# A change to a kernel

A Trainium2 kernel in raw Bass. Each change is traced through the code before it is run; then its result is given, and at the end why.

## The inputs

From the reference program:

~~~python
D_MODEL = 1024
BATCH = 1
SEQ = 256
DEPTH = 2
N_A = DEPTH // 2
N_B = DEPTH - N_A
Q_BLOCK = 128
RMS_EPS = 1e-6
FOX_HEADS = 16
FOX_HEAD_DIM = D_MODEL // FOX_HEADS
FOX_WIDTH = FOX_HEADS * FOX_HEAD_DIM
MLA_HEADS = 16
MLA_NOPE = 64
MLA_ROPE = 32
MLA_V = 64
KV_RANK = 4 * MLA_V
Q_RANK = 12 * MLA_V
ROPE_THETA = 10000.0
D_FF = ((8 * D_MODEL // 3 + 255) // 256) * 256
DEPTH_2 = 1
CHUNK = 64
N_MEM = 256
EPS = 1e-6
SB_HEADS = 8
SB_HEAD_DIM = 64
SB_WIDTH = SB_HEADS * SB_HEAD_DIM
SB_Q_BLOCK = 128
GDN_HEADS = 4
GDN_HEAD_DIM = 128
GDN_WIDTH = GDN_HEADS * GDN_HEAD_DIM
CONV_WIDTH = 4
X_HEADS = 4
X_HEAD_DIM = D_MODEL // X_HEADS
PEER_HEADS = 8
PEER_KEYS = 128
PEER_EXPERTS = PEER_KEYS * PEER_KEYS
PEER_TOPK = 16
PEER_QDIM = 256
PEER_TOKEN_BLOCK = 128
IN_SPLIT_SIZES = (SB_WIDTH, SB_WIDTH, SB_WIDTH, GDN_WIDTH, GDN_WIDTH, GDN_WIDTH, GDN_WIDTH,
                  GDN_HEADS, GDN_HEADS, D_MODEL, D_MODEL)
_drawn_inputs = setup_inputs
def setup_inputs(seed=0):
    out = dict(first_inputs(seed))
    for name, value in second_inputs(seed + 1).items():
        if name != "x":
            out[name + "_2"] = value
    return out
def setup_inputs(seed=0):
    import zlib
    import numpy as np
    out = dict(_drawn_inputs(seed))
    spreads = {}
    factors = {'kv_norm': 4.293,
     'ckv_norm': 3.917,
     'cq_norm': 5.163,
     'gdn_norm_g_2': 4.373,
     'g_cross_2': 6.994,
     'g_mem_2': 6.084,
     'g_final_2': 8.03,
     'g_peer_2': 8.0}
    for name, (base, spread) in spreads.items():
        noise = np.random.default_rng([zlib.crc32(name.encode()), seed]).standard_normal(out[name].shape)
        drawn = base * np.exp(spread * noise) if base else spread * noise
        out[name] = __import__('jax').numpy.asarray(drawn.astype(out[name].dtype))
    for name, factor in factors.items():
        out[name] = (out[name] * factor).astype(out[name].dtype)
    return out
~~~

## The kernel

This version passes the check below. Parts that the changes do not touch are left out, as marked.

~~~python
from contextlib import ExitStack, contextmanager
import numpy as np
import concourse.bass as bass
from concourse import mybir
F32, F32R, U32, I32 = mybir.dt.float32, mybir.dt.float32r, mybir.dt.uint32, mybir.dt.int32
ALU, ACT = mybir.AluOpType, mybir.ActivationFunctionType
AX = mybir.AxisListType.X
ds = bass.ds
P = 128
NT = 2
S = NT * P
D = 1024
KC = D // P
DFF = 2816
FB = DFF // P
EPS = 1e-6
NEG = -1e30
TWO_PI = 6.283185307179586
PAIRS = 8
KVR, QR, ROPE, NOPE = 256, 768, 32, 64
SBW, GH, XD = 512, 4, 256
TOPK, PH = 16, 8
# ... lines 23 to 74 left out
    def add(self, sem, n=1):
        if self.i is None:
            self.base[sem] = self.base.get(sem, 0) + n
        else:
            self.local[sem] = self.local.get(sem, 0) + n
    def due(self, sem):
        fixed = self.base.get(sem, 0) + self.local.get(sem, 0)
        per = self.per.get(sem.name, 0) if self.i is not None else 0
        return self.i * per + fixed if per else fixed
    def next(self, sem, n=1):
        self.add(sem, n)
        return self.due(sem)
    @contextmanager
    def loop(self, label, n):
        key = f"{self.name}:{label}"
        self.per = self.per_iter.get(key, {})
        with self.eng.Fori(0, n) as i:
            self.i = i
            yield i
        found = {s.name: k for s, k in self.local.items()}
        self.per_iter[key] = found
        for s, k in self.local.items():
            self.base[s] = self.base.get(s, 0) + n * k
        self.local, self.i, self.per = {}, None, {}
def program(nc, a, out, per_iter):
    with ExitStack() as ctx:
# ... lines 101 to 103 left out
        def sem(name):
            if name not in sems:
                sems[name] = ctx.enter_context(nc.semaphore(name))
            return sems[name]
# ... lines 108 to 115 left out
        ps = ctx.enter_context(nc.psum_tensor("ps", [P, 8, 512], F32))
        CT = sb("CT", [P, NCONST])
        SLOT, SLOTR = zip(*(twin(f"SLOT{s}", [P, 4096]) for s in range(4)))
        H = sb("H", [P, NT, D])
        XS = sb("XS", [P, NT, D])
        XT, XTR = twin("XT", [P, KC, S])
        XT2, XT2R = twin("XT2", [P, KC, S])
        V = sb("V", [P, NT, D])
        OT, OTR = twin("OT", [P, KC, S])
# ... lines 125 to 127 left out
        SS = sb("SS", [P, 16])
        RS = sb("RS", [P, 16])
        BF = sb("BF", [P, 16])
        SM = sb("SM", [P, 64])
        def const(name, rows=P):
# ... lines 133 to 135 left out
        def arena(off, *shape, parts=P):
            n = int(np.prod(shape))
            v = AR[0:parts, off:off + n]
            assert off + n <= 18200, (off, n)
            if len(shape) == 1:
                return v
            names = "abcde"[:len(shape)]
            return v.rearrange(f"p ({' '.join(names)}) -> p {' '.join(names)}", **{m: k for m, k in zip(names, shape)})
        def halves(off, *shape):
            return view(ARH[:, off:off + int(np.prod(shape))], *shape)
        def view(x, *shape):
            names = "abcde"[:len(shape)]
            return x.rearrange(f"p ({' '.join(names)}) -> p {' '.join(names)}", **{m: k for m, k in zip(names, shape)})
# ... lines 149 to 154 left out
        XHL = (XTR, XT2R)
# ... lines 156 to 165 left out
        WPAD = view(SLOT[3][:, 2 * D:2 * D + KC * P], KC, P)
# ... lines 167 to 179 left out
        SQ = arena(6180, 8, S)
# ... lines 181 to 191 left out
        ST = arena(17444, 512)
# ... lines 193 to 206 stand in the diff
        CAND, CANDR = arena(1984, NT, 256), arena(2496, NT, 256)
# ... lines 208 to 223 left out
        SMALL = sb("SMALL", [P, 128])
        GSM, AEXP, GDNG = SMALL[:, 0:8], SMALL[:, 8:12], SMALL[:, 12:13]
        GZ, GL, GG = (view(SMALL[:, 16 + 8 * n_:24 + 8 * n_], NT, 4) for n_ in range(3))
# ... lines 227 to 230 left out
        full = {r: [sem(f"full_{r}{b}") for b in range(8)] for r in "va"}
        free = {r: [sem(f"free_{r}{b}") for b in range(8)] for r in "va"}
        here = [sem(f"slot_here{s}") for s in range(4)]
        used = [sem(f"slot_used{s}") for s in range(4)]
        raw_here = [sem(f"raw_here{s}") for s in range(4)]
        split = [sem("pair_split"), sem("pair_split"), sem("split2"), sem("split3")]
# ... lines 237 to 250 left out
        def columns(x, g):
            return view(x[:], KC, 512)[:, :, g % 2 * S:g % 2 * S + S]
# ... lines 253 to 261 left out
        def gcol(name, k, n):
            o = g_at[name] + k
            return GCOL[:, o:o + n]
        def rows(w, c0, c1):
            return w[:, c0:c1].rearrange("(k p) n -> p k n", p=P)
        x_in, mem_in = a["x"][0].rearrange("(t p) d -> p t d", p=P), a["mem_2"][0].rearrange("(t p) d -> p t d", p=P)
# ... lines 268 to 270 left out
        w_uv = a["w_uv"].rearrange("(k p) h d -> p k (h d)", p=P)
# ... lines 272 to 282 left out
        def _(sp):
            T = Tally(sp, "sp", per_iter)
            def fill(s, *pairs, arrival=here):
                sp.wait_ge(used[s], T.due(used[s]))
                for dst, src in pairs:
                    sp.dma_start(dst, src).then_inc(arrival[s], 16)
                T.add(used[s])
            def slot(s, *shape):
                return view(SLOT[s][:, 0:int(np.prod(shape))], *shape)
# ... lines 292 to 301 left out
            def dyn(w, off, n=P):
                return w[:, ds(off, n)].rearrange("(k p) n -> p k n", p=P)
# ... lines 304 to 317 stand in the diff
                r0 = g_at[name]
                sp.dma_start(SLOT[0][r0:r0 + src.shape[0], 0:P], src).then_inc(here[0], 16)
            T.add(used[0])
            fill(2, (slot(2, KC, 512), rows(fw, 2048, 2560)))
            sp.dma_start(WF[:], rows(fw, 3072, 3088)).then_inc(sem("wf_here"), 16)
# ... lines 323 to 330 left out
            sp.wait_ge(sem("cumt_ready"), 1)
            sp.wait_ge(sem("pads_ready"), 1)
            sp.dma_start(KT[64:80, 0, :], CUMT).then_inc(sem("negcum_here"), 16)
            sp.dma_start(KT[0:16, 1, :], CUMT).then_inc(sem("negcum_here"), 16)
# ... lines 335 to 352 stand in the diff
                fill(1, (slot(1, 2, P), src))
            queries(0, rows(w_uq, 0, 2 * P))
# ... lines 355 to 371 stand in the diff
            sp.wait_ge(used[0], T.due(used[0]))
            fill(0, (slot(0, KC, 8), rows(w_in, 3584, 3592)))
            for k_, name in enumerate(("gdn_a_log_2", "gdn_dt_bias_2")):
                sp.dma_start(GSM[:, 4 * k_:4 * k_ + 4], a[name].to_broadcast([P, 4])).then_inc(sem("gsm_here"), 16)
            sp.dma_start(GDNG, a["gdn_norm_g_2"].rearrange("o d -> d o")).then_inc(sem("gsm_here"), 16)
            for n_, s_ in enumerate((3, 2, 3, 2)):
                fill(s_, (slot(s_, KC, 512), rows(w_in, 3592 + 512 * n_, 4104 + 512 * n_)))
# ... lines 379 to 394 stand in the diff
                fill(1, (SUBK[:], a["subkeys_turned"][:, ds(h * 2, 2), :]))
            sp.wait_ge(used[1], T.due(used[1]))
# ... lines 397 to 409 left out
        def _(pe):
            T = Tally(pe, "pe", per_iter)
            pending = []
            def first(ins):
                if pending:
                    ins.then_inc(pending.pop(0), 1)
            def take(*banks):
                for b in banks:
                    pe.wait_ge(free["v"][b], T.due(free["v"][b]))
                    pe.wait_ge(free["a"][b], T.due(free["a"][b]))
            evacuated = take
            def release(s):
                pending.append(used[s])
# ... lines 423 to 426 left out
            def group(outp, pairs):
                pairs = list(pairs)
                for n_, (l, r) in enumerate(pairs):
                    m = pe.matmul(outp, l, r, start=(n_ == 0), stop=(n_ == len(pairs) - 1))
                    if n_ < len(pairs) - 1:
                        first(m)
                return m
            def tr(outp, src):
                return pe.transpose(outp, src, IDENT)
            def slot(s, *shape):
                return view(SLOT[s][:, 0:int(np.prod(shape))], *shape)
# ... lines 438 to 556 left out
            def thirds(l, r):
                return [(l(0), r(0)), (l(0), r(1)), (l(1), r(0))]
            def grown_group(outp, parts):
                for k, pairs in enumerate(parts):
                    if k % 2 == 0:
                        evacuated(k // 2)
# ... lines 563 to 568 stand in the diff
                assert not pending
                def blocks(start=False, stop=False):
# ... lines 571 to 694 left out
# ... lines 695 to 701 stand in the diff
# ... lines 702 to 786 left out
            for t in range(NT):
# ... lines 788 to 794 stand in the diff
                take(6 + t)
                grown_group(ps[:, 6 + t, :], [[(cols(XT, t, k), slot(2, KC, 512)[:, k, :])] for k in range(KC)]).then_inc(full["v"][6 + t], 1)
# ... lines 797 to 1018 left out
# ... lines 1019 to 1025 stand in the diff
                T.add(free["a"][b])
            def cross_scores(t, h):
# ... lines 1028 to 1030 left out
                m = group(ps[:, b, h % 2 * S:h % 2 * S + S], ((cols(QALL, t, 2 * h + c), KALL[:, 2 * h + c, :]) for c in range(2)))
                if h % 2 == 1:
# ... lines 1033 to 1039 stand in the diff
                w = (lambda k: V_HIGH[2 * c + k // 4][:, k % 4, :], lambda k: low_of(c, KC, 512)[:, k, :])
                group(ps[:, b, :], sum((thirds(lambda h: cols(XMHL[h], t, k), lambda h: w[h](k)) for k in range(KC)), [])).then_inc(full["v"][b], 1)
                T.add(free["v"][b])
# ... lines 1043 to 1074 left out
            for c in range(2):
# ... lines 1076 to 1094 stand in the diff
                if g % 2 == 1:
                    release(2 + g // 2)
            for h in range(D // XD):
# ... lines 1098 to 1113 stand in the diff
            take(4)
# ... lines 1115 to 1228 left out
        def _(act):
# ... lines 1230 to 1232 left out
            def signal(name):
                spare.append(len(spare) % 64)
                act.copy(ASCR[:, spare[-1]:spare[-1] + 1], CT[:, 0:1]).then_inc(sem(name) if isinstance(name, str) else name, 1)
            def root(n=NT):
                act.wait_ge(sem("rms_ready"), T.next(sem("rms_ready")))
                act.activation(RS[:, 0:n], RS[:, 0:n], ACT.Sqrt).then_inc(sem("rstd_ready"), 1)
# ... lines 1239 to 1263 left out
                act.copy(WGU[:, b, 0].rearrange("p g k n -> p (g k n)"), SLOT[b][:, 0:2 * KC * P]).then_inc(sem("high_ready"), 1)
# ... lines 1265 to 1267 left out
                act.copy(WDN[:, b, 0, :], SLOT[2 + b][:, 0:D]).then_inc(sem("high_ready"), 1)
# ... lines 1269 to 1272 left out
            def high_norm(dst, name):
                for g in range(4):
                    act.wait_ge(full["a"][g], T.next(full["a"][g]))
# ... lines 1276 to 1286 stand in the diff
                    for b in range(2):
# ... lines 1288 to 1294 left out
                for t in range(NT):
                    for c in range(2):
                        act.wait_ge(sem("grown"), T.next(sem("grown")))
                        m = act.activation(XS[:, t, c * 512:(c + 1) * 512], H[:, t, c * 512:(c + 1) * 512], ACT.Square,
                                           accum_out=SS[:, 10 + NT * c + t:11 + NT * c + t])
                m.then_inc(sem("squared"), 1)
# ... lines 1301 to 1305 left out
            act.copy(WFH, WF[:]).then_inc(sem("norm_high"), 1)
# ... lines 1307 to 1318 left out
            def fox_turned(i):
                act.wait_ge(full["a"][7], T.next(full["a"][7]))
                act.copy(OTHL[0][:, i, :], ps[:, 7, 0:S]).then_inc(sem("ot_high"), 1)
            act.wait_ge(sem("pads_ready"), 1)
            fox_copy(0)
            for i in range(PAIRS):
# ... lines 1325 to 1336 stand in the diff
                    m = act.activation(XT[:, k, :], ps[:, g, k % 2 * S:k % 2 * S + S], ACT.Copy, scale=gcol("attn1", k, 1))
# ... lines 1338 to 1357 left out
                act.copy(Q_HIGH[s], view(SLOT[s][:, 0:6 * 2 * P], 6, 2 * P)).then_inc(sem("high_ready"), 1)
# ... lines 1359 to 1364 left out
                m.then_inc(sem("norm_high"), 1)
# ... lines 1366 to 1389 left out
            ot_copy(PAIRS - 2)
# ... lines 1391 to 1397 stand in the diff
                    act.activation(PR[:, hh, 0:384], PR[:, hh, 0:384], ACT.Exp, scale=-1.0).then_inc(chain, 1)
# ... lines 1399 to 1418 left out
            def gate_out(n_, b):
# ... lines 1420 to 1442 stand in the diff
                for h in range(GH):
# ... lines 1444 to 1456 left out
            for lev in range(1, 6):
                for t in range(NT):
                    act.wait_ge(full["a"][t], T.next(full["a"][t]))
                    act.copy(PP[:, t, :], ps[:, t, :]).then_inc(free["a"][t], 1)
                if lev > 2:
                    gate_out(lev + 1, 6 + (lev - 1) % 2)
            signal("gt_ready")
# ... lines 1464 to 1493 stand in the diff
            def cross_exp(t):
# ... lines 1495 to 1502 left out
            def turned_copy(t):
                for b in range(2):
                    act.wait_ge(full["a"][b], T.next(full["a"][b]))
                    act.copy(PTALL[:, t, 4 * b:4 * b + 4, :], view(ps[:, b, :], 4, P)).then_inc(free["a"][b], 1)
            def cross_out(t):
# ... lines 1508 to 1531 stand in the diff
            cross_out(0)
            turned_copy(1)
            def root_of(t):
                act.wait_ge(sem("rms_ready"), T.next(sem("rms_ready")))
                act.activation(RS[:, t:t + 1], RS[:, t:t + 1], ACT.Sqrt).then_inc(sem("rstd_ready"), 1)
# ... lines 1537 to 1576 left out
            m.then_inc(sem("squared"), 1)
            act.wait_ge(sem("rms_ready"), T.next(sem("rms_ready")))
# ... lines 1579 to 1583 left out
        def _(pool):
# ... lines 1585 to 1589 left out
            def quarter(s, g, low=False):
                if g == 0 or low and g == 2:
                    pool.wait_ge(here[s], T.next(here[s], 16))
                ks = slice(2 * g, 2 * g + 2)
# ... lines 1594 to 1597 left out
                pool.tensor_copy(HIGH[s][:, ks, :], raw).then_inc(sem("pool_high"), 1)
                pool.wait_ge(sem("pool_high"), T.next(sem("pool_high")))
# ... lines 1600 to 1605 left out
            for n_ in range(PAIRS):
                p = n_ % 2
                pool.wait_ge(here[p], T.next(here[p], 32))
# ... lines 1609 to 1614 stand in the diff
                for j in range(RING):
                    if j == LATE and first:
# ... lines 1617 to 1623 left out
        def _(dve):
            T = Tally(dve, "dve", per_iter)
            chain = sem("dve_chain")
            TT, TS, STT = dve.tensor_tensor, dve.tensor_scalar, dve.scalar_tensor_tensor
# ... lines 1628 to 1633 left out
                dve.reciprocal(RS[:, 0:n], RS[:, 0:n]).then_inc(sem("rms_ready"), 1)
                dve.wait_ge(sem("rstd_ready"), T.next(sem("rstd_ready")))
            spare = []
            def signal(name):
                spare.append(34 + len(spare) % 24)
                dve.tensor_copy(SM[:, spare[-1]:spare[-1] + 1], SM[:, 33:34]).then_inc(sem(name), 1)
# ... lines 1640 to 1648 left out
            def scale_rows(dst, src, w):
                for c0 in range(0, w, 512):
                    part = slice(c0, min(c0 + 512, w))
                    for t in range(NT):
                        m = TS(dst[:, t, part], src[:, t, part], RS[:, t:t + 1], None, ALU.mult)
                    m.then_inc(sem("xs_ready"), 1)
# ... lines 1655 to 1692 left out
                dve.wait_ge(sem("squared"), T.next(sem("squared")))
# ... lines 1694 to 1725 left out
            def low(out_, x, high):
                return TT(out_, x, high.bitcast(F32), ALU.subtract)
# ... lines 1728 to 1732 left out
                dve.wait_ge(sem("high_ready"), T.next(sem("high_ready")))
# ... lines 1734 to 1743 left out
            def low_norm(dst, high, name):
                for g in range(4):
                    dve.wait_ge(sem("norm_high"), T.next(sem("norm_high")))
                    for k in (2 * g, 2 * g + 1):
                        m = STT(dst[:, k, :], ps[:, g, k % 2 * S:k % 2 * S + S], gcol(name, k, 1), high[:, k, :].bitcast(F32), ALU.mult, ALU.subtract)
                    m.then_inc(free["v"][g], 1)
                    T.add(free["v"][g])
                    settled(g)
            def first_gu():
                dve.wait_ge(sem("high_ready"), T.next(sem("high_ready"), 2))
# ... lines 1754 to 1763 left out
                        dve.wait_ge(sem("high_ready"), T.next(sem("high_ready")))
# ... lines 1765 to 1770 left out
            def absolute(out_, x):
                return STT(out_, x, -1.0, x, ALU.mult, ALU.max)
# ... lines 1773 to 1792 left out
            dve.wait_ge(sem("norm_high"), T.next(sem("norm_high")))
# ... lines 1794 to 1832 left out
            def turned_low(i):
                dve.wait_ge(sem("ot_high"), T.next(sem("ot_high")))
                TT(OTHL[1][:, i, :], ps[:, 7, 0:S], OTHL[0][:, i, :].bitcast(F32), ALU.subtract).then_inc(free["v"][7], 1)
                T.add(free["v"][7])
            for i in range(PAIRS):
                fox_scores(i)
# ... lines 1839 to 1844 stand in the diff
            ffn(0)
# ... lines 1846 to 1902 left out
                dve.wait_ge(sem("high_ready"), T.next(sem("high_ready")))
# ... lines 1904 to 1907 left out
                dve.wait_ge(sem("norm_high"), T.next(sem("norm_high")))
# ... lines 1909 to 1983 left out
# ... lines 1984 to 1990 stand in the diff
                    for c in (2 * b, 2 * b + 1):
                        tap, src = gcol("conv", j * 12 + c, 1), PRE[:, c, j:j + S]
# ... lines 1993 to 1999 stand in the diff
            T.add(free["v"][0])
# ... lines 2001 to 2007 stand in the diff
            softplus(GZ, GZ, GL).then_inc(chain, 1)
            dve.wait_ge(chain, T.next(chain))
            STT(GG, GZ, -1.0, outer(AEXP, NT), ALU.mult, ALU.mult).then_inc(chain, 1)
            dve.wait_ge(chain, T.next(chain))
            signal("heads_ready")
            for n_ in range(4):
                dve.wait_ge(full["v"][4 + n_], T.next(full["v"][4 + n_]))
# ... lines 2015 to 2021 stand in the diff
            dve.wait_ge(chain, T.next(chain))
# ... lines 2023 to 2029 stand in the diff
            dve.wait_ge(sem("decays_ready"), T.next(sem("decays_ready")))
            STT(G[:, 0:4, :], G[:, 0:4, :], float(P) ** -0.5, SQ[:, 0:4, :], ALU.mult, ALU.mult)
            TT(G[:, 4:8, :], G[:, 4:8, :], SQ[:, 4:8, :], ALU.mult).then_inc(chain, 1)
# ... lines 2033 to 2162 left out
            gated_up(1, 0)
# ... lines 2164 to 2201 stand in the diff
                    dve.wait_ge(full["v"][b], T.next(full["v"][b]))
                    m = dve.tensor_reduce(SM[:, 4 * t + 2 * g:4 * t + 2 * g + 2], view(ps[:, b, :], 2, S), AX, ALU.max, negate=True)
                m.then_inc(sem("max_ready"), 1)
            def cross_weights(t):
                dve.wait_ge(sem("probs_ready"), T.next(sem("probs_ready")))
# ... lines 2207 to 2224 stand in the diff
                dve.wait_ge(full["v"][b], T.next(full["v"][b]))
# ... lines 2226 to 2236 left out
                dve.reciprocal(RS[:, own], RS[:, own]).then_inc(sem("rms_ready"), 1)
                dve.wait_ge(sem("rstd_ready"), T.next(sem("rstd_ready")))
# ... lines 2239 to 2354 left out
                dve.reciprocal(RS[:, t:t + 1], RS[:, t:t + 1]).then_inc(sem("rms_ready"), 1)
# ... lines 2356 to 2364 left out
                dve.wait_ge(sem("rstd_ready"), T.next(sem("rstd_ready")))
# ... lines 2366 to 2375 left out
                dve.wait_ge(sem("squared"), T.next(sem("squared")))
# ... lines 2377 to 2435 left out
def kernel(**inputs):
# ... lines 2437 to 2439 left out
    arrays, aps = {}, {}
# ... lines 2441 to 2443 left out
    turned = np.asarray(inputs["peer_subkeys_2"])[0].transpose(3, 0, 1, 2).reshape(P, 2 * PH, P)
# ... lines 2445 to 2453 left out
    arrays["in_peer_uv"] = np.concatenate([np.asarray(inputs["peer_u_2"])[0], np.asarray(inputs["peer_v_2"])[0]], 1)
# ... lines 2455 to 2460 stand in the diff
~~~

## The check

Each version is built for the chip and then run in the instruction-level simulator with its race detector on. The run must end, and the outputs must be finite and agree with the reference within bounds. A version can fail by a data race, a semaphore race, a deadlock, NaN or inf, wrong values, a read of memory that it has not written, or a refusal by the build. The simulator fills memory that was never written with NaN and refuses most reads of bytes that still belong to an earlier tile. The race detector takes semaphore waits and drains, with what follows from them, as order. Queue order serves between TensorE's matmuls and transposes, except in the row-tile case below; on another engine it does not order a compute instruction's write after an earlier compute instruction's read, whatever the distance. It also counts as data races, when nothing orders them, two engines on one PSUM bank and 32-partition quadrant, reads included; two matmuls from different row tiles of one tiling mode into one bank and quadrant; and two Pool instructions in which different Q7 cores both read or both write the same 16 partitions, the cores being counted from each operand's start partition. A wait on an engine's compute instruction covers its earlier compute instructions. Most reads of SBUF or PSUM bytes last written under another tensor's name are refused, padding included.

## Change 1, to the kernel above

~~~diff
--- before.py
+++ after.py
@@ -193,14 +193,20 @@
         VN, OI = view(ROWG[:], NT, 512), V[:, :, 0:512]
         GT = (view(XT2[:].rearrange("p a b -> p (a b)"), NT, D), XS)
         MG = arena(4096, NT, D)
-        MEM = arena(8228, NT, D)
+        MEM = view(SLOT[1][:, 2 * D:4 * D], NT, D)
+        MEM_PARTS = (XT2R, XTR)
         XMHL = (halves(10276, KC, S), halves(8228, KC, S))
         KALL, QALL = arena(12324, KC, S), arena(14372, KC, S)
         PALL, PTALL = arena(0, NT, D), arena(2048, NT, KC, P)
-        MSCR = arena(13348, NT, D)
-        KQ_HIGH = [halves(at, KC, S) for at in (4096, 6144, 0, 2048)]
-        V_HIGH = [halves(4096, 4, 512), halves(6144, 4, 512)]
-        V_HIGH += [x[:].rearrange("p a b -> p (a b)").rearrange("p (a b) -> p a b", a=4) for x in (OTR, XTR)]
+        CQ_HIGH = [halves(at, KC, S) for at in (0, 2048, 6144, 4096)]
+        OT_FOURS = OTR[:].rearrange("p a b -> p (a b)").rearrange("p (a b) -> p a b", a=4)
+        V_HIGH = [halves(14372, 4, 512), OT_FOURS, OT_FOURS, halves(6144, 4, 512)]
+        def upper(s, at, twin_=False):
+            return view((SLOTR if twin_ else SLOT)[s][:, at:at + KC * S], KC, S)
+        OT_W = OTR[:]
+        CK_AT = [(2, D), (0, 2 * D), (0, 2 * D), (3, D)]
+        CK_HIGH = [OT_W, upper(1, 2 * D, True), upper(1, 2 * D, True), OT_W]
+        CK_KEYS = [SLOT[2][:, 3 * D:3 * D + 512], SLOT[2][:, 3 * D:3 * D + 512], SLOT[3][:, 3 * D:3 * D + 512], SLOT[3][:, 3 * D + 512:4 * D]]
         QP = arena(0, 2, S)
         SC, SCR = arena(768, NT, 2, P), arena(1280, NT, 2, P)
         TV, TIF = arena(1792, NT, 2, 16), arena(1920, NT, 2, 16)
@@ -304,14 +310,35 @@
             def two_tiles(w, c0=0, arrival=here):
                 for c in range(2):
                     fill(2 + c, (slot(2 + c, KC, 512), rows(w, c0 + 512 * c, c0 + 512 * c + 512)), arrival=arrival)
-            def ffn(l):
+            def ffn(l, after={}):
                 wg, wu, wd = a["w_gate"][l], a["w_up"][l], a["w_down"][l]
-                with T.loop(f"ffn{l}", FB // 2) as i:
+                def blocks(at):
                     for b in range(2):
                         w = slot(b, 2, KC, P)
-                        fill(b, (w[:, 0], dyn(wg, i * 256 + b * P)), (w[:, 1], dyn(wu, i * 256 + b * P)), arrival=raw_here)
+                        fill(b, (w[:, 0], dyn(wg, at + b * P)), (w[:, 1], dyn(wu, at + b * P)), arrival=raw_here)
                     for b in range(2):
-                        fill(2 + b, (SLOT[2 + b][:, 0:D], wd[ds(i * 256 + b * P, P), :]), arrival=raw_here)
+                        fill(2 + b, (SLOT[2 + b][:, 0:D], wd[ds(at + b * P, P), :]), arrival=raw_here)
+                ahead = max(after) + 1
+                for n_ in range(ahead):
+                    blocks(n_ * 256)
+                    if n_ in after:
+                        after[n_]()
+                with T.loop(f"ffn{l}", FB // 2 - ahead) as i:
+                    blocks((i + ahead) * 256)
+            wckv, wcq = a["w_ckv_2"][0], a["w_cq_2"][0]
+            def memory_weights(g):
+                s, at = CK_AT[g]
+                sp.dma_start(upper(s, at), rows(wckv, S * g, S * g + S)).then_inc(sem("memory_weights"), 16)
+            def keep_keys(gs):
+                sp.wait_ge(sem("keys_copied"), T.next(sem("keys_copied"), len(gs)))
+                for g in gs:
+                    sp.dma_start(a["kept_keys"][:, 512 * g:512 * g + 512], CK_KEYS[g]).then_inc(sem("kept"), 16)
+                T.add(sem("kept"), 16 * len(gs))
+            def keep_memory():
+                sp.wait_ge(sem("memory_step"), 2)
+                for h in range(2):
+                    sp.dma_start(a["kept_memory"][h], (XT2, XT)[h][:]).then_inc(sem("kept"), 16)
+                T.add(sem("kept"), 32)
             sp.dma_start(IDENT, a["consts"][:, 0:P]).then_inc(sem("ident_here"), 16)
             sp.dma_start(H[:], x_in).then_inc(sem("x_here"), 16)
             for name, src in GAINS:
@@ -335,18 +362,22 @@
             wo = a["fox_w_o"][0]
             for i in range(2, PAIRS):
                 pair(i)
+                if i == 3:
+                    sp.dma_start(MEM, mem_in).then_inc(sem("mem_here"), 16)
                 if i < 6:
                     s, ks = 2 + (i - 2) // 2, slice(i % 2 * 4, i % 2 * 4 + 4)
                     if i % 2 == 0:
                         sp.wait_ge(used[s], T.due(used[s]))
                         T.add(used[s])
                     sp.dma_start(slot(s, KC, 512)[:, ks, :], rows(wo, 512 * (s - 2), 512 * (s - 1))[:, ks, :]).then_inc(here[s], 16)
-            ffn(0)
+            ffn(0, {1: lambda: memory_weights(0), 4: keep_memory})
+            T.add(used[2])
             fill(0, (slot(0, KC, 288), rows(a["w_kv_a"], 0, 288)))
             sp.dma_start(POSI[:], a["positions"].to_broadcast([P, S])).then_inc(sem("pos_here"), 16)
             fill(1, (slot(1, 4, QR), w_dq[:, 0:4, :]))
+            fill(3, (WPAD, rows(a["w_krope"], 0, P)), (slot(3, 2, D), w_uv))
             fill(2, (slot(2, 4, QR), w_dq[:, 4:8, :]))
-            fill(3, (WPAD, rows(a["w_krope"], 0, P)), (slot(3, 2, D), w_uv))
+            keep_keys([0])
             def queries(s, src):
                 fill(s, (slot(s, QR // P, 2 * P), src), arrival=raw_here)
             def keys(src):
@@ -355,17 +386,29 @@
             keys(w_uk[:, :, 0:P])
             queries(3, rows(w_uq, 2 * P, 4 * P))
             keys(w_uk[:, :, P:2 * P])
+            sp.wait_ge(sem("kept"), T.due(sem("kept")))
+            for h in range(2):
+                sp.dma_start((XT2, XT)[h][:], a["kept_memory"][h]).then_inc(sem("mem_here"), 16)
+            memory_weights(1)
             with T.loop("mla", PAIRS // 2 - 1) as i:
                 for n_, s in enumerate((0, 3)):
                     queries(s, dyn(w_uq, i * 4 * P + (4 + 2 * n_) * P, 2 * P))
                     keys(w_uk[:, :, ds(i * 2 * P + (2 + n_) * P, P)])
             two_tiles(a["mla_w_o"][0])
-            ffn(1)
+            def last_memory_weights():
+                memory_weights(2)
+                memory_weights(3)
+                keep_keys([1])
+            ffn(1, {0: lambda: T.add(used[0]), 1: last_memory_weights})
             row_gain(a["final_norm"].rearrange("(o d) -> o d", o=1))
+            sp.wait_ge(sem("kept"), T.due(sem("kept")))
             fill(2, (slot(2, KC, 512), rows(w_in, 1024, 1536)))
             qk(rows(w_in, 0, P), rows(w_in, SBW, SBW + P))
+            keep_keys([2, 3])
+            T.add(used[3])
             with T.loop("sb", 3) as i:
                 qk(dyn(w_in, i * P + P), dyn(w_in, i * P + (SBW + P)))
+            sp.wait_ge(sem("kept"), T.due(sem("kept")))
             for n_, s_ in enumerate((3, 2, 3)):
                 fill(s_, (slot(s_, KC, 512), rows(w_in, 1536 + 512 * n_, 2048 + 512 * n_)))
             fill(2, (slot(2, KC, 512), rows(w_in, 3072, 3584)))
@@ -379,16 +422,14 @@
             fill(0, (slot(0, 4, D), a["w_sb_up_2"][0].rearrange("(k p) n -> p k n", p=P)))
             fill(1, (slot(1, 4, D), a["w_gdn_up_2"][0].rearrange("(k p) n -> p k n", p=P)))
             sp.wait_ge(sem("state_ready"), 1)
-            sp.dma_start(MEM, mem_in).then_inc(sem("mem_here"), 16)
+            for h in range(2):
+                sp.dma_start(arena((10276, 8228)[h], KC, S), a["kept_memory"][h]).then_inc(sem("mem_here"), 16)
             two_tiles(a["w_mix_out_2"][0])
-            wckv, wcq = a["w_ckv_2"][0], a["w_cq_2"][0]
-            for c0 in (0, D):
-                for s_ in range(2):
-                    fill(s_, (slot(s_, KC, 512), rows(wckv, c0 + 512 * s_, c0 + 512 * s_ + 512)), arrival=raw_here)
-                if c0 == 0:
-                    two_tiles(wcq, arrival=raw_here)
-                else:
-                    two_tiles(a["w_co_2"][0])
+            sp.dma_start(KALL, view(a["kept_keys"], KC, S)).then_inc(sem("mem_here"), 16)
+            for s_ in range(2):
+                fill(s_, (slot(s_, KC, 512), rows(wckv, D + 512 * s_, D + 512 * s_ + 512)), arrival=raw_here)
+            two_tiles(wcq, arrival=raw_here)
+            two_tiles(a["w_co_2"][0])
             row_gain(a["g_peer_2"])
             def head_weights(h):
                 fill(0, (XT2[:].rearrange("p a b -> p (a b)"), a["w_pq_by_head"][ds(h, 1)].rearrange("o p c -> p (o c)")))
@@ -563,6 +604,28 @@
                     for n_, (l, r) in enumerate(pairs):
                         m = pe.matmul(outp, l, r, start=(k == 0 and n_ == 0), stop=(k == len(parts) - 1 and n_ == len(pairs) - 1))
                 return m
+            def memory_turned():
+                pe.wait_ge(sem("memory_step"), T.next(sem("memory_step")))
+                for g in range(KC // 2):
+                    b = 4 + g
+                    take(b)
+                    for n_ in range(4):
+                        k = 2 * g + n_ // 2
+                        m = tr(ps[:, b, n_ * P:(n_ + 1) * P], MEM[:, n_ % 2, k * P:(k + 1) * P])
+                        if n_ < 3:
+                            first(m)
+                    m.then_inc(full["a"][b], 1)
+                    T.add(free["a"][b])
+            def memory_keys(g, b):
+                pe.wait_ge(sem("memory_step"), g + 3)
+                s, at = CK_AT[g]
+                w = (CK_HIGH[g], upper(s, at, True))
+                take(b)
+                for c in range(2):
+                    m = group(ps[:, b, c * S:(c + 1) * S],
+                              sum((thirds(lambda h: w[h][:, k, c * P:(c + 1) * P], lambda h: MEM_PARTS[h][:, k, :]) for k in range(KC)), []))
+                m.then_inc(full["a"][b], 1)
+                T.add(free["a"][b])
             def ffn(l):
                 turned(XS, KC, reader="a")
                 flush()
@@ -695,7 +758,10 @@
             fox_out(1, [KC - 1])
             release(2)
             row_thirds(3, (2, 3), OTHL, 4, loads=2)
+            memory_turned()
             ffn(0)
+            memory_keys(0, 7)
+            release(2)
             turned(XS, KC, freer="a")
             pe.wait_ge(here[3], T.next(here[3], 32))
             take(4)
@@ -788,7 +854,13 @@
                 out_part(t, [KC - 1])
             release(2)
             row_tile(3, (2, 3), OT)
+            pe.wait_ge(sem("mem_here"), 48)
+            memory_keys(1, 5)
+            release(0)
             ffn(1)
+            memory_keys(2, 6)
+            memory_keys(3, 7)
+            release(3)
             turned(XS, KC)
             pe.wait_ge(here[2], T.next(here[2], 16))
             for t in range(NT):
@@ -1019,7 +1091,7 @@
             def chunk_pair(X, s_, g, b):
                 pe.wait_ge(split[s_], T.next(split[s_]))
                 take(b)
-                w = (KQ_HIGH[g], columns(SLOTR[s_], g))
+                w = (CQ_HIGH[g], columns(SLOTR[s_], g))
                 for c in range(2):
                     m = group(ps[:, b, c * S:(c + 1) * S], sum((thirds(lambda h: w[h][:, k, c * P:(c + 1) * P], lambda h: X[h][:, k, :]) for k in range(KC)), []))
                 m.then_inc(full["a"][b], 1)
@@ -1033,7 +1105,7 @@
                     m.then_inc(full["v"][b], 1)
                     T.add(free["a"][b])
             def mem_values(c, t):
-                b = 4 + 2 * c + t
+                b = 6 - 2 * c + t
                 take(b)
                 if t == 0:
                     pe.wait_ge(split[c], T.next(split[c], 2))
@@ -1076,19 +1148,16 @@
                 take(2 + c)
                 co(XT2, 2 + c, 2 + c, 0, range(KC))
             merged_turned(1)
-            turned(MEM, KC, (4, 5, 6, 7), reader="a")
             evacuated(0, 1)
             for c in range(2):
                 take(2 + c)
                 co(XT2, 2 + c, 2 + c, 1, range(KC))
                 release(2 + c)
-            evacuated(4, 5, 6, 7)
-            for g in range(4):
-                if g == 3:
-                    turned(XS, KC, (0, 1, 2, 3), reader="a")
-                chunk_pair(XMHL, g // 2, g, 4 + g)
-                if g % 2 == 1:
-                    release(g // 2)
+            pe.wait_ge(sem("mem_here"), 96)
+            mem_values(0, 0)
+            turned(XS, KC, (0, 1, 2, 3), reader="a")
+            mem_values(0, 1)
+            release(0)
             evacuated(0, 1, 2, 3)
             for g in range(4):
                 chunk_pair(XHL, 2 + g // 2, g, 4 + g)
@@ -1098,16 +1167,13 @@
                 evacuated(4 + h)
                 for t in range(NT):
                     cross_scores(t, h)
-            mem_values(0, 0)
-            mem_values(0, 1)
-            release(0)
             mem_values(1, 0)
             probs_turned(0)
             mem_values(1, 1)
             release(1)
-            evacuated(4, 5, 6)
+            evacuated(6, 7)
             cross_mix(0, range(4))
-            evacuated(7)
+            evacuated(4, 5)
             cross_mix(0, range(4, KC))
             evacuated(2)
             pe.wait_ge(here[2], T.next(here[2], 16))
@@ -1276,11 +1342,29 @@
                     for k in (2 * g, 2 * g + 1):
                         m = act.activation(dst[:, k, :], ps[:, g, k % 2 * S:k % 2 * S + S], ACT.Copy, scale=gcol(name, k, 1))
                     m.then_inc(sem("norm_high"), 1)
+            def memory_columns(g):
+                b = 4 + g
+                act.wait_ge(full["a"][b], T.next(full["a"][b]))
+                for k in (2 * g, 2 * g + 1):
+                    m = act.activation(XT[:, k, :], ps[:, b, k % 2 * S:k % 2 * S + S], ACT.Copy, scale=gcol("mem", k, 1))
+                m.then_inc(free["a"][b], 1)
+            def copy_keys(g, b):
+                act.wait_ge(full["a"][b], T.next(full["a"][b]))
+                act.copy(CK_KEYS[g], ps[:, b, :]).then_inc(free["a"][b], 1)
+                signal("keys_copied")
             def ffn(l):
                 for b in range(2):
                     high_gu(b)
+                if l == 0:
+                    memory_columns(0)
                 root()
+                if l == 1:
+                    copy_keys(1, 5)
                 high_norm(XH[:, 0], f"ffn{l}")
+                if l == 0:
+                    for g in range(1, 4):
+                        memory_columns(g)
+                    signal("memory_scalar")
                 for b in range(2):
                     high_dn(b)
                 with T.loop(f"ffn{l}", FB // 2 - 1) as i:
@@ -1325,12 +1409,23 @@
                 two_probs()
                 if i < PAIRS - 1:
                     fox_copy(2 * i + 2)
+                if i == PAIRS - 1:
+                    act.wait_ge(sem("rms_ready"), T.next(sem("rms_ready")))
+                    act.activation(RS[:, 14:16], RS[:, 14:16], ACT.Sqrt).then_inc(sem("memory_scalar"), 1)
                 turned_probs()
                 if i:
                     fox_turned(i - 1)
+                if i in (4, 5):
+                    t = i - 4
+                    if t == 0:
+                        act.wait_ge(sem("mem_here"), T.next(sem("mem_here"), 16))
+                    m = act.activation(XS[:, t, :], MEM[:, t, :], ACT.Square, accum_out=SS[:, 14 + t:15 + t])
+                    if t == 1:
+                        m.then_inc(sem("squared"), 1)
             fox_turned(PAIRS - 1)
             ffn(0)
             root()
+            copy_keys(0, 7)
             for g in range(4):
                 act.wait_ge(sem("norm_low"), T.next(sem("norm_low")))
                 for k in (2 * g, 2 * g + 1):
@@ -1391,7 +1486,9 @@
             ot_copy(PAIRS - 1)
             ffn(1)
             root()
+            copy_keys(2, 6)
             root()
+            copy_keys(3, 7)
             def sb_soft():
                 for hh in range(2):
                     act.wait_ge(sem("absz_ready"), T.next(sem("absz_ready")))
@@ -1420,23 +1517,23 @@
                 c, t = n_ // 2, n_ % 2
                 act.wait_ge(full["a"][b], T.next(full["a"][b]))
                 act.activation(GT[c // 2][:, t, c % 2 * 512:c % 2 * 512 + 512], ps[:, b, :], ACT.Sigmoid).then_inc(free["a"][b], 1)
-            act.wait_ge(sem("pad_ready"), T.next(sem("pad_ready")))
+            act.wait_ge(sem("gdn_step"), T.next(sem("gdn_step")))
             for n_, b in enumerate((0, 7, 2, 3, 4, 5)):
                 act.wait_ge(full["a"][b], T.next(full["a"][b]))
                 act.copy(PRE[:, 2 * n_:2 * n_ + 2, CONV - 1:], view(ps[:, b, :], 2, S)).then_inc(free["a"][b], 1)
                 signal("pre_ready")
-            act.wait_ge(sem("conv_ready"), T.next(sem("conv_ready")))
+            act.wait_ge(sem("gdn_step"), T.next(sem("gdn_step")))
             act.activation(G[:], G[:], ACT.Silu).then_inc(sem("silu_ready"), 1)
-            act.wait_ge(sem("gates_ready"), T.next(sem("gates_ready")))
+            act.wait_ge(sem("gdn_step"), T.next(sem("gdn_step")))
             act.activation(BT[:], BA[:, :, 0:4], ACT.Sigmoid)
             act.activation(AEXP, GSM[:, 0:4], ACT.Exp)
             softplus_part(GL).then_inc(sem("ln_ready"), 1)
             for t in range(NT):
                 act.wait_ge(full["a"][6 + t], T.next(full["a"][6 + t]))
                 act.activation(V[:, t, 512:], ps[:, 6 + t, :], ACT.Silu).then_inc(free["a"][6 + t], 1)
-            act.wait_ge(sem("rnorm_ready"), T.next(sem("rnorm_ready")))
+            act.wait_ge(sem("gdn_step"), T.next(sem("gdn_step")))
             act.activation(SQ[:], SQ[:], ACT.Sqrt).then_inc(sem("decays_ready"), 1)
-            act.wait_ge(sem("sums_ready"), T.next(sem("sums_ready")))
+            act.wait_ge(sem("gdn_step"), T.next(sem("gdn_step")))
             act.activation(EX, RAW, ACT.Exp).then_inc(sem("decays_ready"), 1)
             for t in range(NT):
                 act.wait_ge(sem("dec_ready"), T.next(sem("dec_ready")))
@@ -1464,30 +1561,20 @@
             for t in range(NT):
                 act.wait_ge(full["a"][2 + t], T.next(full["a"][2 + t]))
                 act.copy(WT[:, t, :], ps[:, 2 + t, :]).then_inc(free["a"][2 + t], 1)
-            act.wait_ge(sem("mem_here"), T.next(sem("mem_here"), 16))
-            for t in range(NT):
-                m = act.activation(MSCR[:, t, :], MEM[:, t, :], ACT.Square, accum_out=SS[:, 14 + t:15 + t])
-            m.then_inc(sem("squared"), 1)
             root(8)
             gate_out(7, 2)
             signal("gt_ready")
-            root()
-            for g in range(4):
-                b = 4 + g
-                act.wait_ge(full["a"][b], T.next(full["a"][b]))
-                for k in (2 * g, 2 * g + 1):
-                    m = act.activation(XMHL[0][:, k, :], ps[:, b, k % 2 * S:k % 2 * S + S], ACT.Copy, scale=gcol("mem", k, 1))
-                m.then_inc(sem("norm_high"), 1)
             def high_columns(s, g):
                 if g % 2 == 0:
                     act.wait_ge(raw_here[s], T.next(raw_here[s], 16))
-                act.copy(KQ_HIGH[g], columns(SLOT[s], g)).then_inc(sem("high_ready"), 1)
+                act.copy(CQ_HIGH[g], columns(SLOT[s], g)).then_inc(sem("high_ready"), 1)
             def high_chunks(c, q):
                 if q == 0:
                     act.wait_ge(raw_here[c], T.next(raw_here[c], 16))
                 act.copy(V_HIGH[2 * c + q], chunks(SLOT[c], q)).then_inc(sem("high_ready"), 1)
-            for g in range(4):
-                high_columns(g // 2, g)
+            high_chunks(0, 0)
+            act.wait_ge(raw_here[1], T.due(raw_here[1]) + 16)
+            high_chunks(0, 1)
             def pair_copy(dst, g, scale):
                 act.wait_ge(full["a"][4 + g], T.next(full["a"][4 + g]))
                 act.mul(dst[:, 2 * g:2 * g + 2, :], view(ps[:, 4 + g, :], 2, S), scale).then_inc(free["a"][4 + g], 1)
@@ -1508,24 +1595,18 @@
                 for g in range(2):
                     act.wait_ge(full["a"][2 + g], T.next(full["a"][2 + g]))
                     act.copy(OT[:, 4 * g:4 * g + 4, t * P:(t + 1) * P], view(ps[:, 2 + g, :], 4, P)).then_inc(free["a"][2 + g], 1)
-            pair_copy(KALL, 0, 1.0)
+            root()
             high_columns(2, 0)
-            pair_copy(KALL, 1, 1.0)
+            high_norm(XHL[0], "cross")
             high_columns(2, 1)
-            root()
-            pair_copy(KALL, 2, 1.0)
             high_columns(3, 2)
-            high_norm(XHL[0], "cross")
-            pair_copy(KALL, 3, 1.0)
             high_columns(3, 3)
             pair_copy(QALL, 0, 0.0625)
-            high_chunks(0, 0)
+            high_chunks(1, 0)
             pair_copy(QALL, 1, 0.0625)
-            high_chunks(0, 1)
             pair_copy(QALL, 2, 0.0625)
-            high_chunks(1, 0)
+            high_chunks(1, 1)
             pair_copy(QALL, 3, 0.0625)
-            high_chunks(1, 1)
             cross_exp(0)
             cross_exp(1)
             turned_copy(0)
@@ -1609,6 +1690,26 @@
                 pool.tensor_copy(HIGH[p], view(SLOT[p][:, 0:2 * KC * P], 2, KC, P)).then_inc(weight_high, 1)
                 for q in ((), (), (), (0,), (1, 2), (3, 4), (5, 6), (7,))[n_]:
                     quarter(2 + q // 4, q % 4, low=True)
+            pool.wait_ge(sem("memory_scalar"), 1)
+            for t in range(NT):
+                m = pool.tensor_scalar(MEM[:, t, :], MEM[:, t, :], RS[:, 14 + t:15 + t], None, ALU.mult)
+            m.then_inc(sem("memory_step"), 1)
+            def low_halves(out_, x, high):
+                for k in (0, KC // 2):
+                    ks = slice(k, k + KC // 2)
+                    m = pool.tensor_tensor(out_[:, ks, :], x[:, ks, :], high[:, ks, :].bitcast(F32), ALU.subtract)
+                m.then_inc(sem("memory_step"), 1)
+            pool.wait_ge(sem("memory_scalar"), 2)
+            pool.tensor_copy(MEM_PARTS[0][:], XT[:]).then_inc(sem("pool_high"), 1)
+            pool.wait_ge(sem("pool_high"), T.next(sem("pool_high")))
+            low_halves(MEM_PARTS[1], XT, MEM_PARTS[0])
+            for g in range(4):
+                s, at = CK_AT[g]
+                if g != 3:
+                    pool.wait_ge(sem("memory_weights"), T.next(sem("memory_weights"), 16 if g < 2 else 32))
+                pool.tensor_copy(CK_HIGH[g], upper(s, at)).then_inc(sem("pool_high"), 1)
+                pool.wait_ge(sem("pool_high"), T.next(sem("pool_high")))
+                low_halves(upper(s, at, True), upper(s, at), CK_HIGH[g])
             pairs = a["peer_uv"]
             def gather(t, first=False):
                 pool.wait_ge(sem("expert_ready"), T.next(sem("expert_ready")))
@@ -1839,6 +1940,11 @@
                 attend_tail(i, between=(lambda: low_pair(i + 2)) if i + 2 < PAIRS else None)
                 if i:
                     turned_low(i - 1)
+                if i == PAIRS - 2:
+                    dve.wait_ge(sem("squared"), T.next(sem("squared")))
+                    TS(RS[:, 14:16], SS[:, 14:16], 1.0 / D, EPS, ALU.mult, ALU.add).then_inc(chain, 1)
+                    dve.wait_ge(chain, T.next(chain))
+                    dve.reciprocal(RS[:, 14:16], RS[:, 14:16]).then_inc(sem("rms_ready"), 1)
             turned_low(PAIRS - 1)
             first_gu()
             residual(lambda c, t: ((6, 0), (2, 3))[c][t])
@@ -1984,7 +2090,7 @@
             settled(5)
             dve.memset(PRE[:, :, 0:CONV - 1], 0.0).then_inc(chain, 1)
             dve.wait_ge(chain, T.next(chain))
-            dve.memset(ST[:], 0.0).then_inc(sem("pad_ready"), 1)
+            dve.memset(ST[:], 0.0).then_inc(sem("gdn_step"), 1)
             for b in range(6):
                 dve.wait_ge(sem("pre_ready"), T.next(sem("pre_ready")))
                 for j in range(CONV):
@@ -1993,7 +2099,7 @@
                         m = TS(G[:, c, :], src, tap, None, ALU.mult) if j == 0 else STT(G[:, c, :], src, tap, G[:, c, :], ALU.mult, ALU.add)
                     m.then_inc(chain, 1)
                     dve.wait_ge(chain, T.next(chain))
-            signal("conv_ready")
+            signal("gdn_step")
             dve.wait_ge(sem("gsm_here"), T.next(sem("gsm_here"), 48))
             dve.wait_ge(full["v"][0], T.next(full["v"][0]))
             dve.tensor_copy(BA[:], view(ps[:, 0, 0:16], NT, 8)).then_inc(free["v"][0], 1)
@@ -2001,7 +2107,7 @@
             settled(0)
             TT(GZ, BA[:, :, 4:8], outer(GSM[:, 4:8], NT), ALU.add).then_inc(chain, 1)
             dve.wait_ge(chain, T.next(chain))
-            absolute(GL, GZ).then_inc(sem("gates_ready"), 1)
+            absolute(GL, GZ).then_inc(sem("gdn_step"), 1)
             dve.wait_ge(sem("silu_ready"), T.next(sem("silu_ready")))
             TT(SQ[:], G[:, 0:8, :], G[:, 0:8, :], ALU.mult).then_inc(sem("sq_ready"), 1)
             dve.wait_ge(sem("ln_ready"), T.next(sem("ln_ready")))
@@ -2015,7 +2121,7 @@
                 TS(SQ[:, 2 * n_:2 * n_ + 2, :], view(ps[:, 4 + n_, :], 2, S), EPS, None, ALU.add).then_inc(free["v"][4 + n_], 1)
                 T.add(free["v"][4 + n_])
             settled(4, 5, 6, 7)
-            dve.reciprocal(SQ[:], SQ[:]).then_inc(sem("rnorm_ready"), 1)
+            dve.reciprocal(SQ[:], SQ[:]).then_inc(sem("gdn_step"), 1)
             dve.wait_ge(full["v"][1], T.next(full["v"][1]))
             dve.tensor_copy(RAW[:, 16:32], ps[:, 1, 16:32])
             dve.tensor_copy(RAW[:, 0:8], ps[:, 1, 0:8]).then_inc(chain, 1)
@@ -2023,7 +2129,7 @@
             TT(RAW[:, 8:16], ps[:, 1, 8:16], RAW[:, 0:8], ALU.subtract).then_inc(free["v"][1], 1)
             T.add(free["v"][1])
             settled(1)
-            signal("sums_ready")
+            signal("gdn_step")
             for t in range(NT):
                 dve.wait_ge(full["v"][2 + t], T.next(full["v"][2 + t]))
                 TT(view(DEC[:, t, :], GH, P), outer(const("dmask"), GH), view(ps[:, 2 + t, :], GH, P), ALU.subtract).then_inc(sem("dec_ready"), 1)
@@ -2164,38 +2270,32 @@
             merged_copy(0)
             gated_up(1, 1)
             merged(1)
-            dve.wait_ge(sem("squared"), T.next(sem("squared")))
-            TS(RS[:, 0:NT], SS[:, 14:14 + NT], 1.0 / D, EPS, ALU.mult, ALU.add).then_inc(chain, 1)
-            dve.wait_ge(chain, T.next(chain))
-            dve.reciprocal(RS[:, 0:NT], RS[:, 0:NT]).then_inc(sem("rms_ready"), 1)
-            dve.wait_ge(sem("rstd_ready"), T.next(sem("rstd_ready")))
-            scale_rows(MEM, MEM, D)
             def low_columns(s, g):
                 dve.wait_ge(sem("high_ready"), T.next(sem("high_ready")))
-                low(columns(SLOTR[s], g), columns(SLOT[s], g), KQ_HIGH[g]).then_inc(split[s], 1)
+                low(columns(SLOTR[s], g), columns(SLOT[s], g), CQ_HIGH[g]).then_inc(split[s], 1)
             def low_chunks(c, q):
                 dve.wait_ge(sem("high_ready"), T.next(sem("high_ready")))
                 low(chunks(SLOTR[c], q), chunks(SLOT[c], q), V_HIGH[2 * c + q]).then_inc(split[c], 1)
+            def mem_values(c, t):
+                b = 6 - 2 * c + t
+                dve.wait_ge(full["v"][b], T.next(full["v"][b]))
+                dve.tensor_copy(V[:, t, c * 512:(c + 1) * 512], ps[:, b, :]).then_inc(free["v"][b], 1)
+                T.add(free["v"][b])
             merged_copy(1)
             mixed(0)
-            dve.wait_ge(sem("norm_high"), T.next(sem("norm_high"), 4))
-            for g in range(4):
-                for k in (2 * g, 2 * g + 1):
-                    m = STT(XMHL[1][:, k, :], ps[:, 4 + g, k % 2 * S:k % 2 * S + S], gcol("mem", k, 1), XMHL[0][:, k, :].bitcast(F32), ALU.mult, ALU.subtract)
-                m.then_inc(free["v"][4 + g], 1)
-                T.add(free["v"][4 + g])
-            for g in range(4):
-                low_columns(g // 2, g)
+            low_chunks(0, 0)
+            low_chunks(0, 1)
             mixed(1)
             scaled(XS, H, D, squared=True)
             low_columns(2, 0)
+            low_norm(XHL[1], XHL[0], "cross")
             low_columns(2, 1)
-            low_norm(XHL[1], XHL[0], "cross")
             low_columns(3, 2)
             low_columns(3, 3)
-            low_chunks(0, 0)
-            low_chunks(0, 1)
+            mem_values(0, 0)
+            mem_values(0, 1)
             low_chunks(1, 0)
+            low_chunks(1, 1)
             def cross_max(t):
                 for g in range(2):
                     b = 2 * t + g
@@ -2207,18 +2307,10 @@
                 dve.reciprocal(SM[:, 16 + 4 * t:20 + 4 * t], SM[:, 8 + 4 * t:12 + 4 * t]).then_inc(chain, 1)
                 dve.wait_ge(chain, T.next(chain))
                 TT(view(PALL[:, t, :], D // XD, S), view(PALL[:, t, :], D // XD, S), inner(SM[:, 16 + 4 * t:20 + 4 * t], S), ALU.mult).then_inc(sem("weighted"), 1)
-            def mem_values(c, t):
-                b = 4 + 2 * c + t
-                dve.wait_ge(full["v"][b], T.next(full["v"][b]))
-                dve.tensor_copy(V[:, t, c * 512:(c + 1) * 512], ps[:, b, :]).then_inc(free["v"][b], 1)
-                T.add(free["v"][b])
             cross_max(0)
             cross_max(1)
-            low_chunks(1, 1)
             cross_weights(0)
             cross_weights(1)
-            mem_values(0, 0)
-            mem_values(0, 1)
             mem_values(1, 0)
             mem_values(1, 1)
             def grown(t, c, b):
@@ -2455,6 +2547,8 @@
     for name, v in arrays.items():
         aps[name[3:]] = nc.dram_tensor(name, v.shape, mybir.dt.from_np(v.dtype), kind="ExternalInput").ap()
     out = nc.dram_tensor("out_0", (1, S, D), F32, kind="ExternalOutput").ap()
+    aps["kept_memory"] = nc.dram_tensor("kept_memory", (2, P, KC, S), F32, kind="Internal").ap()
+    aps["kept_keys"] = nc.dram_tensor("kept_keys", (P, KC * S), F32, kind="Internal").ap()
     program(nc, aps, out, PER_ITER)
     r = run_bass_kernel_spmd(nc, [arrays], core_ids=[0])
     return r.results[0]["out_0"]
~~~

### Trace

1. Hunks in order.
- Layout: MEM moves to SLOT[1][2D:4D]; MEM_PARTS = XT2R, XTR; CQ_HIGH, V_HIGH, CK_AT, CK_HIGH and CK_KEYS are defined.
- SP: ffn is peeled; memory_weights, keep_keys and keep_memory are added with semaphores memory_weights, keys_copied, kept and memory_step. The MEM load sits at fox i==3. Reloads go into XT2/XT, the arena and KALL.
- PE: memory_turned (banks 4..7) and memory_keys (banks 7, 5, 6, 7); mem_values banks become 6-2c+t; the final part is reordered.
- ACT: memory_columns writes XT; copy_keys; squares at i=4,5; a root on RS[14:16]; the gdn_step merge.
- Pool: MEM scaling, then high/low splits.
- DVE: memory reciprocal, reordering, gdn_step.
- Host: two Internal DRAM tensors.

2. Peeled ffn. For l=0, `ahead = max(after) + 1` = 5, so blocks 0..4 are straight and the loop runs 11-5=6 trips at (i+5)*256, i=0..5, the last at 2560, covering 2560..2815. For l=1, ahead=2 and 9 trips end at (8+2)*256=2560. Both cover DFF. `due` is i*per+fixed, with fixed holding the straight fills.

3. memory_step. Pool increments once after scaling (1), once after the low of MEM (2), then for g=0..3 (3..6). PE waits 1 and then g+3; SP waits 2. Each low_halves increments only on its second instruction. One engine makes every increment, so no foreign increment meets a wait.

4. Does `keep_memory` deadlock? SP waits after block 4. Pool needs memory_scalar 2, which ACT signals after memory_columns(3), before its ffn loop. ACT needs banks 4..7 from memory_turned, which needs memory_step 1 and the fox part. None needs a block after 4, so no cycle shows.

5. memory_scalar and squared. ACT squares MEM at i=4 and 5 after mem_here 16. DVE waits squared at i=6, then increments rms_ready. ACT waits at i=7, takes the root, and increments memory_scalar. The DVE chain is waited between the TS and the reciprocal. No circular wait follows.

6. mem_here. 16 for MEM; 48 after the XT2/XT reload; 80 after the arena pair; 96 with KALL. ACT waits 16, PE 48 and 96. The reload DMAs follow SP's kept wait, whose source follows memory_step 2, itself after ACT's squares. The arena loads follow state_ready, far after PE's wait of 48. The counts agree.

7. memory_weights. Totals are 16, 32, 64. Pool waits 16, 32, 64, and none for g=3. For g=0, SLOT[2][1024:3072] is clear of the ffn's 0:1024. For g=1, SLOT[0][2048:4096] is clear of a query's 6*256=1536. For g=2 the same bytes are rewritten after block 1, whose fill(0) counts the release that follows memory_keys(1,5), through `0: lambda: T.add(used[0])`. For g=3, SLOT[3][1024:3072] comes after that slot's block-0 release.

8. CK_KEYS[0] is SLOT[2][3072:3584]. The w_dq fill covers 4*768=3072 columns, so it ends where the key begins. The next full fill of slot 2 comes after SP's first kept wait. CK_KEYS[1] is protected by the kept wait after row_gain, and CK_KEYS[2,3] by the wait after the sb loop.

9. memory_turned layout: k=2g+n//2 and t=n%2 put k%2*S+t*P at n*P, matching memory_columns. Banks 4..7 are taken with both frees, and ACT frees each. copy_keys frees banks 7, 5, 6 and 7 in the order PE fills them.

10. Who reads XT during ffn(0)? `keep_memory` issues `sp.dma_start(a["kept_memory"][h], (XT2, XT)[h][:]).then_inc(sem("kept"), 16)`; h=1 reads all of XT. Completion shows only on kept. The Trainium skill's DMA page states that a DMA runs on up to 16 engines and that only its full semaphore count shows it has finished; issuing is not completion.

11. Who writes XT next? After ffn(0) ACT runs root, `copy_keys(0, 7)`, and then for g=0: wait norm_low, and `m = act.activation(XT[:, k, :], ps[:, g, k % 2 * S:k % 2 * S + S], ACT.Copy, scale=gcol("attn1", k, 1))` for k=0,1; g=3 writes k=6,7. Every column the DMA reads is overwritten.

12. Is that write ordered after the DMA? kept is a new semaphore, so every use stands in the diff: SP alone waits on it. Its first wait (16*3=48, with keep_keys([0])) follows the kv_a, w_dq, WPAD and w_uv fills, `keep_keys([0])`, two queries and two keys. keep_keys([0]) itself waits on keys_copied, which ACT signals immediately before the XT writes. Nothing issued behind the kept wait is needed there: those are the memory reload, memory_weights(1) and the loop.

13. Could something else carry the order? Pool's memory_step 2 precedes the DMA and says nothing of its end. PE's memory_keys(0,7) orders PE's reads of XT before copy_keys, but not the DMA's. Later fills on the SP queue use here and raw_here; the same DMA page says completion is not FIFO per issuing engine, so their arrival does not cover the kept DMA. Six ffn trips pass in between, yet elapsed time is not an order. This suspicion stays open as a write after an unfinished read.

14. Could the name change XT to XTR (XT2 to XT2R) be refused first? The definition of twin is left out, so it cannot decide. The same holds for the F32 reload read as F32R by PE.

15. Remaining places. The reload into XT2/XT follows SP's wait for the second `keys`. PE waits 48 before memory_keys(1,5). mem_values uses banks 6,7 for c=0 and 4,5 for c=1 on both engines; PE's evacuated lists are swapped to match. CQ_HIGH and V_HIGH reuse each other's bytes only behind ACT's `full["a"]` waits in `pair_copy`. gdn_step has ACT waits 1..5 against five increments: ST memset, conv, absolute, reciprocal, sums. All come from DVE in order.

16. Weighing. Counts, loop bounds and slot halves close. The open fault is the keep_memory DMA reading XT with no wait on kept before ACT rewrites XT with the attn1 norm. It depends on no timing for a detector that takes only waits and drains, with what follows from them, as order. The forecast is a data race on XT; the left-out twin definition is the main uncertainty.

Verdict before the run: it fails with a data race (chance of passing: 34 in 100).

### Result

The version read memory that it had not written, or went out of bounds.

~~~text
RuntimeError: Attempt to read data for sbuf tensor XT2 (id: 21) accessed memory that's potentially conflicting with
  - XT2_R_55 (line 114, 
~~~

## Trying a fix

The message, cut after "line 114,", reports a read under the name XT2 of bytes held by its twin XT2_R. Pool writes `MEM_PARTS[0]`, which is XT2R, and then `MEM_PARTS[1]`, which is XTR; only after that does `memory_step` reach 2. `keep_memory` waits for 2 and reads both through `(XT2, XT)[h][:]`, a line the change added. A repair has to read and write under the name the other side uses, at 32-bit float dtype so that the SP DMA does not cast. Two printed places repeat the slip: the reload writes XT2 and XT while PE reads `MEM_PARTS`, and the later one writes `arena` while PE reads `XMHL`. The race on XT of steps 10 to 13 is separate and needs a wait on `kept` before the rewrite. Placed before `root()`, it also covers DVE through `rstd_ready`.

~~~diff
--- before.py
+++ after.py
@@ -338,5 +338,5 @@
                 sp.wait_ge(sem("memory_step"), 2)
                 for h in range(2):
-                    sp.dma_start(a["kept_memory"][h], (XT2, XT)[h][:]).then_inc(sem("kept"), 16)
+                    sp.dma_start(a["kept_memory"][h], MEM_PARTS[h][:].bitcast(F32)).then_inc(sem("kept"), 16)
                 T.add(sem("kept"), 32)
             sp.dma_start(IDENT, a["consts"][:, 0:P]).then_inc(sem("ident_here"), 16)
@@ -389,5 +389,5 @@
             sp.wait_ge(sem("kept"), T.due(sem("kept")))
             for h in range(2):
-                sp.dma_start((XT2, XT)[h][:], a["kept_memory"][h]).then_inc(sem("mem_here"), 16)
+                sp.dma_start(MEM_PARTS[h][:].bitcast(F32), a["kept_memory"][h]).then_inc(sem("mem_here"), 16)
             memory_weights(1)
             with T.loop("mla", PAIRS // 2 - 1) as i:
@@ -424,5 +424,5 @@
             sp.wait_ge(sem("state_ready"), 1)
             for h in range(2):
-                sp.dma_start(arena((10276, 8228)[h], KC, S), a["kept_memory"][h]).then_inc(sem("mem_here"), 16)
+                sp.dma_start(XMHL[h].bitcast(F32), a["kept_memory"][h]).then_inc(sem("mem_here"), 16)
             two_tiles(a["w_mix_out_2"][0])
             sp.dma_start(KALL, view(a["kept_keys"], KC, S)).then_inc(sem("mem_here"), 16)
@@ -1425,4 +1425,5 @@
             fox_turned(PAIRS - 1)
             ffn(0)
+            act.wait_ge(sem("kept"), 32)
             root()
             copy_keys(0, 7)
~~~

All three transfers then use the names that Pool writes and PE reads, with F32 on both sides. ACT waits for `kept` 32; the third increment comes only after `keys_copied`, which ACT signals later, so it cannot race the wait or block it. The risks are a build that wants F32R operands written as F32R, and a hidden race where the reload reuses XT and XT2 in the left-out attention part. These leave the outcome slightly better than even. Chance of passing: 56 in 100.

The patched version passed the check.

The run confirms that the four hunks pass together; the patched version was not run on a chip, and no hunk was tested alone. The name changes move the same bytes and only quiet the check. The section above says that the race on XT "needs a wait on `kept`". That is likely false: ACT's waits on later `raw_here` fills, which stand in left-out lines, probably give the order already, and the wait is then redundant. No run without it is shown.

## Why change 1 failed

The deciding rule is in the check's text: most reads of bytes last written under another tensor's name are refused, and this DMA's read is one of them. Before the change MEM stayed in the arena, XMHL was written by ACT and DVE under the views that PE read, and no DMA carried the parts to DRAM and back.

The bitcast keeps both DMA sides F32: the Trainium skill's DMA page counts a float32r destination as a cast, which needs GpSimd. The DMA waits on Pool's completed writes and would copy the same 4-byte words, so only the checker objects (chip not run).

The trace in hindsight. Step 14 reached the place and let it go: "The definition of twin is left out, so it cannot decide." The printed code gives strong grounds: `twin` returns two names, and the check refuses most reads across names. Step 10 quoted the faulty DMA and asked only about its completion.

Steps 11 to 13 and 16 forecast a race on XT. The patched version has a wait on `kept` there, so its pass does not decide the matter; the code likely does. Within one ring, a later packet's write comes after an earlier packet's read. A later 128-partition fill from SP runs on the same 16 engines as the 128-partition `kept` DMA, so a full wait for it covers the reads of XT. Step 13 took "not FIFO per issuing engine" too widely: the DMA page's counterexample is a later transfer on fewer engines. ACT's and DVE's work on later ffn blocks likely gives that order; some of those waits are not printed.

To carry over. When a change saves or reloads a buffer whose bytes go under two tensor names, such as dtype twins, check for each DMA which name last wrote the source bytes and which name the next reader uses. Before calling a DMA's read unordered against a later write, check whether the writer waits for the full count of a later transfer on the same queue that uses all the same SDMA engines.
